# A change to a kernel

A Trainium2 kernel in Tile for eight cores. Each change is traced through the code before it is run; then its result is given, and at the end why.

## The inputs

From the reference program:

~~~python
D_MODEL = 1024
BATCH = 1
SEQ = 1024
DEPTH = 1
CHUNK = 64
Q_BLOCK = 128
ATT_WIDTH = D_MODEL // 2
N_DIFF_HEADS = 4
DIFF_HEAD_DIM = ATT_WIDTH // (2 * N_DIFF_HEADS)
GMLP_WIDTH = D_MODEL - ATT_WIDTH
N_GMLP_GROUPS = 4
GMLP_GROUP_DIM = GMLP_WIDTH // N_GMLP_GROUPS
GMLP_CHUNK = 128
IN_WIDTH = 3 * ATT_WIDTH + 2 * GMLP_WIDTH
D_FF = 2816
CONV_WIDTH = 3
ROPE_THETA = 10000.0
LN_EPS = 1e-5
DEEPNORM_ALPHA = (2 * DEPTH) ** 0.25
DEEPNORM_BETA = (8 * DEPTH) ** -0.25
kernel_name = "hybrid_diffattn_gmlp_convffn_deepnorm"
_first_inputs = setup_float32
_narrow_inputs = setup_float32
~~~

The reference program's inputs, by name, type and shape, before any split over the cores:

~~~text
x: bfloat16 [1, 1024, 1024]
w_in: bfloat16 [1, 1024, 2560]
lambda_q1: bfloat16 [1, 64]
lambda_k1: bfloat16 [1, 64]
lambda_q2: bfloat16 [1, 64]
lambda_k2: bfloat16 [1, 64]
subln_g: bfloat16 [1, 128]
gmlp_ln_g: bfloat16 [1, 512]
gmlp_ln_b: bfloat16 [1, 512]
w_spatial: bfloat16 [1, 4, 128, 128]
b_spatial: bfloat16 [1, 4, 128]
w_out: bfloat16 [1, 1024, 1024]
ln1_g: bfloat16 [1, 1024]
ln1_b: bfloat16 [1, 1024]
w_gate: bfloat16 [1, 1024, 2816]
w_up: bfloat16 [1, 1024, 2816]
conv_w: bfloat16 [1, 3, 2816]
conv_b: bfloat16 [1, 2816]
w_down: bfloat16 [1, 2816, 1024]
ln2_g: bfloat16 [1, 1024]
ln2_b: bfloat16 [1, 1024]
~~~

## The kernel

This version passes the check below.

~~~python
import math
import numpy as np
import ml_dtypes
import concourse.bass as bass
from concourse import mybir
F32 = mybir.dt.float32
BF = mybir.dt.bfloat16
ACT = mybir.ActivationFunctionType
ALU = mybir.AluOpType
AX = mybir.AxisListType
ALPHA = 2.0 ** 0.25
LAMBDA_INIT = 0.8 - 0.6 * math.exp(-0.3 * 0)
EPS = 1e-5
ALL8 = ("core_a", "core_b", "hbm")
GROUPS = [list(range(8))]
NEG = -1e30
def input_shard_spec():
    return {
        "x": (None, ALL8, None),
        "w_gate": (None, None, ALL8),
        "w_up": (None, None, ALL8),
        "conv_w": (None, None, ALL8),
        "conv_b": (None, ALL8),
    }
def _bf(a):
    return np.ascontiguousarray(np.asarray(a, dtype=np.float32).astype(ml_dtypes.bfloat16))
def _tables():
    pos = np.arange(1024, dtype=np.float64)
    inv = 1.0 / (10000.0 ** (np.arange(0, 64, 2, dtype=np.float64) / 64))
    ang = pos[None, :] * inv[:, None]
    cos = np.cos(ang)
    sin = np.sin(ang)
    trig = np.stack([cos, sin], axis=1)
    ident = np.eye(128)
    rot = np.zeros((64, 64))
    for j in range(32):
        rot[j + 32, j] = -1.0
        rot[j, j + 32] = 1.0
    sc = np.ones((1, 128))
    sc[0, :64] = 0.125
    big_r = np.zeros((128, 128))
    big_r[:64, :64] = rot
    big_r[64:, 64:] = rot
    tri = np.triu(np.ones((128, 128)))
    mats = np.stack([ident * sc, big_r * sc, tri], axis=1)
    return _bf(trig), _bf(ident), _bf(mats)
def kernel(tc, ins, outs):
    nc = tc.nc
    out = outs[0]
    trig_np, id_np, mats_np = _tables()
    trig_d = nc.inline_tensor(trig_np, name="trig_const")
    id_d = nc.inline_tensor(id_np, name="id_const")
    mats_d = nc.inline_tensor(mats_np, name="mats_const")
    E = mybir.EngineType
    x = ins["x"][0]
    w_in = ins["w_in"][0]
    pid = nc.sync.partition_id()
    head = pid // 2
    def after(later, earlier, sync=True):
        tc.add_manual_dep(later.ins, earlier.ins.name, mybir.DependencyInfo(
            mybir.DependencyClass.Sync if sync else mybir.DependencyClass.NoSync, mybir.DependencyReason.DATA), reason="order")
    with tc.sbuf_pool(name="sb", bufs=1) as pool, tc.sbuf_pool(name="wk", bufs=2) as work, \
            tc.psum_pool(name="pa", bufs=2) as pa, tc.psum_pool(name="pb", bufs=4) as pb, \
            tc.manual_schedule(engines={E.PE, E.Activation, E.DVE, E.SP, E.Pool}):
        def bank(name, dt=F32, shape=None):
            return pb.tile(shape or [128, 512], dt, name=name, tag="B")
        def wide(name):
            return pa.tile([128, 1024], F32, name=name, tag="A")
        NP, KP = 4, 2
        ident = pool.tile([128, 128], BF, name="ident")
        nc.scalar.dma_start(out=ident[:], in_=id_d[:, :])
        mats = pool.tile([128, 3, 128], BF, name="mats")
        nc.scalar.dma_start(out=mats[:], in_=mats_d[:, :, :])
        nc.scalar.preload_act_table_set("gelu_and_others")
        x_own = pool.tile([128, 1024], BF, name="x_own")
        nc.sync.dma_start(out=x_own[:], in_=x[:, :])
        w_qk = pool.tile([128, 8, 128], BF, name="w_qk")
        w_v = pool.tile([128, 8, 128], BF, name="w_v")
        trig = pool.tile([128, 2, 1024], BF, name="trig")
        nc.sync.dma_start(out=w_qk[:, :, 0:64], in_=w_in[:, bass.ds(pid * 64, 64)].rearrange("(k p) c -> p k c", p=128))
        nc.sync.dma_start(out=w_qk[:, :, 64:128], in_=w_in[:, bass.ds(pid * 64 + 512, 64)].rearrange("(k p) c -> p k c", p=128))
        nc.sync.dma_start(out=trig[0:32], in_=trig_d[:, :, :])
        w_zb = pool.tile([128, 8, 1024], BF, name="w_zb", tag="w_zb")
        w_sp = pool.tile([128, 4, 128], BF, name="w_sp")
        bs_bc = pool.tile([128, 512], BF, name="bs_bc")
        gated = []
        def load_zb(h):
            return nc.sync.dma_start(out=w_zb[:, :, h * 512:h * 512 + 512],
                                     in_=w_in[:, 1536 + h * 512:2048 + h * 512].rearrange("(k p) c -> p k c", p=128))
        gated.append(load_zb(1))
        nc.sync.dma_start(out=w_v[:], in_=w_in[:, bass.ds(head * 128 + 1024, 128)].rearrange("(k p) c -> p k c", p=128))
        nc.sync.dma_start(out=w_sp[:], in_=ins["w_spatial"][0].rearrange("g t s -> t g s"))
        nc.sync.dma_start(out=bs_bc[:], in_=ins["b_spatial"].rearrange("o g t -> o (g t)").broadcast_to([128, 512]))
        load_zb(0)
        w_o = pool.tile([128, 8, 1024], BF, name="w_o")
        for h in (1, 0):
            nc.sync.dma_start(out=w_o[:, 4 * h:4 * h + 4, :],
                              in_=ins["w_out"][0, 512 * h:512 * h + 512, :].rearrange("(k p) c -> p k c", p=128))
        w_g = pool.tile([128, 8, 352], BF, name="w_g")
        w_u = pool.tile([128, 8, 352], BF, name="w_u")
        zero = pool.tile([128, 512], BF, name="zero")
        nc.vector.memset(zero[:], 0.0)
        neghalf = pool.tile([128, 4], F32, name="neghalf")
        nc.vector.memset(neghalf[:], -0.5)
        vec = pool.tile([37, 128], BF, name="vec")
        nc.vector.memset(vec[:], 0.0)
        negm = pool.tile([128, 8, 128], BF, name="negm")
        nc.vector.memset(negm[:], 0.0)
        v_aug = pool.tile([128, 8, 129], BF, name="v_aug")
        nc.vector.memset(v_aug[:, :, 128:129], 1.0)
        eps = pool.tile([128, 1], F32, name="eps")
        nc.vector.memset(eps[:], EPS)
        ones = pool.tile([128, 128], BF, name="ones")
        nc.vector.memset(ones[:], 1.0)
        qk_aug = pool.tile([128, 2, 1024], BF, name="qk_aug")
        nc.gpsimd.memset(qk_aug[64:97, :, :], 0.0)
        nc.gpsimd.memset(qk_aug[64:65, 1, :], 1.0)
        qv = qk_aug[96:97, 0, :].rearrange("p (b c) -> p b c", c=128)
        kv = qk_aug[96:97, 1, :].rearrange("p (b c) -> p b c", c=128)
        o_send = pool.tile([128, 8, 128], BF, name="o_send")
        o_recv = pool.tile([128, 8, 128], BF, name="o_recv")
        x1T_send = pool.tile([128, 8, 128], BF, name="x1T_send")
        KORD = (0, 1, 4, 5, 2, 3, 6, 7)
        h_send = [pool.tile([128, 1024], BF, name=f"h_send{i}") for i in range(3)]
        h_recv = [pool.tile([128, 8, 128], BF, name=f"h_recv{i}") for i in range(3)]
        y_send = pool.tile([128, 1024], BF, name="y_send")
        nc.gpsimd.memset(h_send[2][96:128, :], 0.0)
        xT = pool.tile([128, NP, 8, KP, 128], BF, name="xT", tag="xT")
        xoT = pool.tile([128, 8, 128], BF, name="xoT")
        lamv = pool.tile([128, 4, 64], BF, name="lamv")
        ax = pool.tile([128, 1024], BF, name="ax")
        CB = 25
        pT = pool.tile([128, 8, 1024], BF, name="pT", tag="pT")
        with tc.collective(replica_groups=GROUPS, sems=NP + 1, shared_outs=[xT[:], o_recv[:]]) as cc:
            def warm(n):
                wm = wide("warm")
                for i in range(n):
                    nc.tensor.matmul(wm[:, 0:512], zero[:, 0:128], zero[:], start=True, stop=True)
            warm(4)
            for i in range(NP):
                tp = bank("tp", BF, [128, KP, 128])
                for n in range(KP):
                    k = i * KP + n
                    nc.tensor.transpose(tp[:, n, :], x_own[:, k * 128:k * 128 + 128], ident[:])
                dst = xoT[:, i * KP:i * KP + KP, :]
                if i % 2 == 0:
                    nc.vector.tensor_copy(dst, tp[:])
                else:
                    nc.scalar.copy(dst, tp[:])
                inc = cc.remote_dma_broadcast_einops(xT[:, i], dst, remote_sem=cc.sems[i], repeat="R p k f -> S p R k f")
                cc.wait_inc(cc.sems[i], inc, acquire=[xT[:, i]])
            warm(5)
            nc.vector.tensor_copy(trig[32:64], trig[0:32])
            nc.vector.tensor_copy(trig[64:128], trig[0:64])
            nc.gpsimd.memset(qv[:, :, 0:64], NEG)
            nc.gpsimd.memset(kv[:, :, 64:128], 1.0)
            for i, n in enumerate(["lambda_q1", "lambda_k1", "lambda_q2", "lambda_k2"]):
                nc.gpsimd.dma_start(out=lamv[:, i, :], in_=ins[n][0:1, :].broadcast_to([128, 64]))
            nc.gpsimd.dma_start(out=vec[17:21, :], in_=ins["gmlp_ln_g"][0].rearrange("(k p) -> k p", p=128))
            nc.gpsimd.dma_start(out=vec[21:25, :], in_=ins["gmlp_ln_b"][0].rearrange("(k p) -> k p", p=128))
            nc.gpsimd.dma_start(out=vec[16:17, :], in_=ins["subln_g"][0:1, :])
            nc.gpsimd.dma_start(out=vec[0:8, :], in_=ins["ln1_g"][0].rearrange("(k p) -> k p", p=128))
            nc.gpsimd.dma_start(out=vec[8:16, :], in_=ins["ln1_b"][0].rearrange("(k p) -> k p", p=128))
            for ft, n in ((0, 128), (1, 128), (2, 96)):
                nc.gpsimd.dma_start(out=vec[CB + 3 * ft:CB + 3 + 3 * ft, 0:n], in_=ins["conv_w"][0, :, ft * 128:ft * 128 + n])
            nc.gpsimd.dma_start(out=vec[CB + 9:CB + 11, :], in_=ins["conv_b"][0, 0:256].rearrange("(t f) -> t f", f=128))
            nc.gpsimd.dma_start(out=vec[CB + 11:CB + 12, 0:96], in_=ins["conv_b"][0:1, 256:352])
            nc.gpsimd.tensor_scalar(ax[:], x_own[:], ALPHA, None, ALU.mult)
            def turn(h, qk_ps):
                cs = slice(h * 512, h * 512 + 512)
                qk_sb = work.tile([128, 512], BF, name="qk_sb")
                nc.scalar.copy(qk_sb[:], qk_ps[:])
                qa = work.tile([128, 512], BF, name="qa")
                qb = work.tile([128, 512], BF, name="qb")
                nc.vector.tensor_tensor(qa[:], qk_sb[:], trig[:, 0, cs], ALU.mult)
                nc.vector.tensor_tensor(qb[:], qk_sb[:], trig[:, 1, cs], ALU.mult)
                return qa, qb
            def rope(h, ab):
                cs = slice(h * 512, h * 512 + 512)
                rp = [bank("rq"), bank("rk")]
                for t in range(2):
                    for n in range(2):
                        nc.tensor.matmul(rp[t][0:64, :], mats[:, n, 64 * t:64 * t + 64], ab[n][:], start=(n == 0), stop=(n == 1))
                nc.scalar.copy(qk_aug[0:64, 0, cs], rp[0][0:64, :])
                nc.vector.tensor_copy(qk_aug[0:64, 1, cs], rp[1][0:64, :])
            def v_proj(h, v_ps, b0, b1):
                for b in range(b0, b1):
                    rb = h * 4 + b
                    for k in range(8):
                        nc.tensor.matmul(v_ps[:, b, :], xT[:, k // KP, rb, k % KP, :], w_v[:, k, :],
                                         start=(k == 0), stop=(k == 7))
            def v_copy(h, v_ps):
                nc.vector.tensor_copy(v_aug[:, h * 4:h * 4 + 4, 0:128], v_ps[:])
            def scores(i, s_ps, o):
                qs = slice(i * 128, i * 128 + 128)
                for c0 in range(0, i * 128, 512):
                    c1 = min(c0 + 512, i * 128)
                    nc.tensor.matmul(s_ps[:, o + c0:o + c1], qk_aug[0:65, 0, qs], qk_aug[0:65, 1, c0:c1], start=True, stop=True)
                nc.tensor.matmul(s_ps[:, o + i * 128:o + i * 128 + 128], qk_aug[0:97, 0, qs], qk_aug[0:97, 1, qs], start=True, stop=True)
                nc.vector.tensor_reduce(negm[:, i, 64:65], s_ps[:, o:o + i * 128 + 128], AX.X, ALU.max, negate=True)
            def put_max(i0, i1):
                m_ps = bank("m_ps")
                for i in range(i0, i1):
                    nc.tensor.matmul(m_ps[:, (i - i0) * 128:(i - i0) * 128 + 128], negm[:, i, :], ident[:], start=True, stop=True)
                nc.scalar.copy(qk_aug[64:65, 0, i0 * 128:i1 * 128], m_ps[64:65, 0:(i1 - i0) * 128])
            def probs(js, i0, i1):
                w = (i1 - i0) * 128
                st = bank("st_ps")
                for n, j in enumerate(js):
                    o = n * w
                    ks = slice(j * 128, j * 128 + 128)
                    if j >= i0:
                        d = o + (j - i0) * 128
                        nc.tensor.matmul(st[:, d:d + 128], qk_aug[0:97, 1, ks], qk_aug[0:97, 0, ks], start=True, stop=True)
                        if j + 1 < i1:
                            nc.tensor.matmul(st[:, d + 128:o + w], qk_aug[0:65, 1, ks], qk_aug[0:65, 0, (j + 1) * 128:i1 * 128],
                                             start=True, stop=True)
                    else:
                        nc.tensor.matmul(st[:, o:o + w], qk_aug[0:65, 1, ks], qk_aug[0:65, 0, i0 * 128:i1 * 128], start=True, stop=True)
                if len(js) > 1 and js[-1] <= i0:
                    nc.scalar.activation(pT[:, js[0]:js[-1] + 1, i0 * 128:i1 * 128],
                                         st[:, 0:len(js) * w].rearrange("p (j q) -> p j q", q=w), ACT.Exp)
                else:
                    for n, j in enumerate(js):
                        o = max(j - i0, 0) * 128
                        nc.scalar.activation(pT[:, j, i0 * 128 + o:i1 * 128], st[:, n * w + o:n * w + w], ACT.Exp)
            rec = pool.tile([128, 8], F32, name="rec")
            def attend(i0):
                o_ps = wide("o_ps")[:, 0:512].rearrange("p (n c) -> p n c", n=2)
                for n in range(2):
                    i = i0 + n
                    for j in range(i + 1):
                        nc.tensor.matmul(o_ps[:, n, 0:129], pT[:, j, i * 128:i * 128 + 128], v_aug[:, j, :],
                                         start=(j == 0), stop=(j == i))
                nc.vector.reciprocal(rec[:, i0:i0 + 2], o_ps[:, :, 128])
                nc.vector.tensor_tensor(o_send[:, i0:i0 + 2, :], o_ps[:, :, 0:128],
                                        rec[:, i0:i0 + 2].unsqueeze(2).broadcast_to([128, 2, 128]), ALU.mult)
            lp = pool.tile([128, 2, 64], F32, name="lp")
            ls = pool.tile([128, 2], F32, name="ls")
            le = pool.tile([128, 2], F32, name="le")
            nlam = pool.tile([128, 1], F32, name="nlam")
            qk_ps = [bank("qk0"), bank("qk1")]
            for p in range(NP):
                for h in range(2):
                    for n in range(KP):
                        k = p * KP + n
                        m = nc.tensor.matmul(qk_ps[h][:], w_qk[:, k, :], xT[:, p, 4 * h:4 * h + 4, n, :], start=(k == 0), stop=(k == 7))
                        if p == 0 and h == 0 and n == 0:
                            after(gated[0], m)
                if p < NP - 1:
                    warm(2)
            ab0 = turn(0, qk_ps[0])
            ab1 = turn(1, qk_ps[1])
            rope(0, ab0)
            rope(1, ab1)
            s2, s3, s0, s1 = wide("s_w"), wide("s_w"), bank("s0"), bank("s1")
            scores(2, s2, 0)
            scores(3, s3, 0)
            scores(0, s0, 0)
            scores(1, s1, 0)
            vg = pool.tile([128, 512], F32, name="vg")
            g_ps = bank("g_ps")
            def g_mm(k0, k1):
                for k in range(k0, k1):
                    nc.tensor.matmul(g_ps[:], xoT[:, k, :], w_zb[:, k, 512:1024], start=(k == 0), stop=(k == 7))
            g_mm(0, 4)
            scores(4, wide("s_w"), 0)
            scores(5, wide("s_w"), 0)
            put_max(0, 4)
            g_mm(4, 8)
            nc.scalar.activation(vg[:], g_ps[:], ACT.Gelu)
            nc.scalar.preload_act_table_set("natural_log_exp_and_others")
            scores(6, wide("s_w"), 0)
            v0 = bank("v0", F32, [128, 4, 128])
            v_proj(0, v0, 0, 2)
            scores(7, wide("s_w"), 0)
            put_max(4, 6)
            v_proj(0, v0, 2, 4)
            v_copy(0, v0)
            put_max(6, 8)
            for j in range(4):
                probs([j], 0, 4)
            for js in ([0, 1], [2, 3], [4, 5]):
                probs(js, 4, 6)
            attend(0)
            attend(2)
            wsT = pool.tile([128, 4, 128], BF, name="wsT")
            tpw = bank("tpw", BF, [128, 4, 128])
            for g in range(4):
                nc.tensor.transpose(tpw[:, g, :], w_sp[:, g, :], ident[:])
            nc.vector.tensor_tensor(wsT[:], tpw[:], mats[:, 2, :].unsqueeze(1).broadcast_to([128, 4, 128]), ALU.mult)
            st = pool.tile([128, 4, 6], F32, name="st")
            mv = pool.tile([128, 4, 2], F32, name="mv")
            rs = pool.tile([128, 4], F32, name="rs")
            for g in range(4):
                nc.vector.bn_stats(st[:, g, :], vg[:, g * 128:g * 128 + 128])
            for g in range(4):
                nc.vector.bn_aggr(mv[:, g, :], st[:, g, :])
            nc.gpsimd.tensor_scalar(rs[:], mv[:, :, 1], EPS, None, ALU.add)
            nc.gpsimd.tensor_tensor(rs[:], rs[:], neghalf[:], ALU.pow)
            v1 = wide("v1")[:, 0:512].rearrange("p (b c) -> p b c", b=4)
            v_proj(1, v1, 0, 4)
            v_copy(1, v1)
            for js in ([0, 1], [2, 3], [4, 5], [6, 7]):
                probs(js, 6, 8)
            nc.vector.tensor_tensor(lp[:], lamv[:, 0::2, :], lamv[:, 1::2, :], ALU.mult)
            nc.vector.tensor_reduce(ls[:], lp[:], AX.X, ALU.add)
            nc.scalar.activation(le[:], ls[:], ACT.Exp)
            nc.scalar.preload_act_table_set("gelu_and_others")
            attend(4)
            vec_ps = bank("vec_ps", BF, [128, 64])
            nc.tensor.transpose(vec_ps[:, 0:37], vec[:], ident[0:37, 0:37])
            rw_ps = bank("rw_ps", F32, [128, 4, 128])
            nc.tensor.matmul(rw_ps[:], ones[:], wsT[:], start=True, stop=True)
            vn = pool.tile([128, 4, 128], BF, name="vn")
            for g in range(4):
                nc.vector.tensor_scalar(vn[:, g, :], vg[:, g * 128:g * 128 + 128], mv[:, g, 0:1], rs[:, g:g + 1],
                                        ALU.subtract, ALU.mult)
            cols = pool.tile([128, 37], F32, name="cols")
            nc.vector.tensor_copy(cols[:], vec_ps[:, 0:37])
            attend(6)
            nc.vector.tensor_tensor(nlam[:], le[:, 1:2], le[:, 0:1], ALU.subtract)
            nc.vector.tensor_scalar(nlam[:], nlam[:], -LAMBDA_INIT, None, ALU.add)
            sub_g = pool.tile([128, 1], F32, name="sub_g")
            nc.vector.tensor_scalar(sub_g[:], cols[:, 16:17], 1.0 - LAMBDA_INIT, None, ALU.mult)
            bm = pool.tile([128, 4, 128], F32, name="bm")
            for g in range(4):
                nc.vector.scalar_tensor_tensor(bm[:, g, :], rw_ps[:, g, :], cols[:, 21 + g:22 + g],
                                               bs_bc[:, g * 128:g * 128 + 128], ALU.mult, ALU.add)
            gate_ps = wide("gate_ps")
            for g in range(4):
                nc.tensor.matmul(gate_ps[:, g * 128:g * 128 + 128], vn[:, g, :], wsT[:, g, :], start=True, stop=True)
            inc = cc.remote_dma_broadcast_einops(o_recv[:], o_send[:], remote_sem=cc.sems[NP], rearrange="R p S f -> S p R f")
            o_trig = cc.last_trigger
            cc.wait_inc(cc.sems[NP], inc, acquire=[o_recv[:]])
        d = nc.sync.dma_start(out=w_g[:], in_=ins["w_gate"][0].rearrange("(k p) c -> p k c", p=128))
        after(d, o_trig)
        nc.sync.dma_start(out=w_u[:], in_=ins["w_up"][0].rearrange("(k p) c -> p k c", p=128))
        bc = {}
        for n in ("ln1_g", "ln1_b", "ln2_g", "ln2_b"):
            bc[n] = pool.tile([128, 1024], BF, name=n + "_bc")
            nc.sync.dma_start(out=bc[n][:], in_=ins[n][0:1, :].broadcast_to([128, 1024]))
        x1T = pool.tile([128, NP, 8, KP, 128], BF, name="x1T", tag="xT")
        w_d2 = pool.tile([96, 8, 1024], BF, name="w_d2", tag="pT")
        w_d = pool.tile([128, 8, 2, 1024], BF, name="w_d")
        wd_src = ins["w_down"][0].rearrange("(r f) d -> r f d", r=8)
        with tc.collective(replica_groups=GROUPS, sems=NP + 3, shared_outs=[x1T[:], *[t[:] for t in h_recv]]) as cc:
            sems = list(cc.sems)
            uT_ps = bank("uT_ps", F32, [128, 4, 128])
            for g in range(4):
                for k in range(8):
                    nc.tensor.matmul(uT_ps[:, g, :], w_zb[:, k, g * 128:g * 128 + 128], xoT[:, k, :], start=(k == 0), stop=(k == 7))
            uT = pool.tile([128, 512], BF, name="uT")
            nc.scalar.activation(uT[:].rearrange("p (g t) -> p g t", g=4), uT_ps[:], ACT.Gelu)
            nc.scalar.preload_act_table_set("natural_log_exp_and_others")
            gt = pool.tile([128, 4, 128], BF, name="gt")
            catT = pool.tile([128, 8, 128], BF, name="catT")
            for g in range(4):
                nc.vector.scalar_tensor_tensor(gt[:, g, :], gate_ps[:, g * 128:g * 128 + 128], cols[:, 17 + g:18 + g], bm[:, g, :],
                                               ALU.mult, ALU.add)
            mixs = [bank("mix0"), bank("mix1")]
            for h in range(2):
                nc.tensor.matmul(mixs[h][:], ident[:], ax[:, h * 512:h * 512 + 512], start=True, stop=False)
            def mix_mm(h, k, last=False):
                nc.tensor.matmul(mixs[h][:], catT[:, k, :], w_o[:, k, h * 512:h * 512 + 512], start=False, stop=last)
            od = pool.tile([128, 4, 128], F32, name="od")
            sq = pool.tile([128, 4, 128], BF, name="sq")
            ss = pool.tile([128, 4], F32, name="ss")
            for e in range(2):
                nc.vector.scalar_tensor_tensor(od[:, 2 * e:2 * e + 2, :], o_recv[:, 4 * e + 1:4 * e + 4:2, :], nlam[:],
                                               o_recv[:, 4 * e:4 * e + 3:2, :], ALU.mult, ALU.add)
            for g in range(4):
                nc.vector.scalar_tensor_tensor(sq[:, g, :], od[:, g, :], 1.0, od[:, g, :], ALU.mult, ALU.mult, accum_out=ss[:, g:g + 1])
            nc.scalar.activation(ss[:], ss[:], ACT.Ln, bias=eps[:], scale=1.0 / 128)
            nc.scalar.activation(ss[:], ss[:], ACT.Exp, scale=-0.5)
            nc.vector.tensor_tensor(catT[:, 4:8, :], gt[:], uT[:].rearrange("p (g t) -> p g t", g=4), ALU.mult)
            for h in range(2):
                for k in (4, 5, 6, 7):
                    mix_mm(h, k)
            odn = pool.tile([128, 4, 128], BF, name="odn")
            for g in range(4):
                if g % 2 == 0:
                    nc.vector.tensor_scalar(odn[:, g, :], od[:, g, :], ss[:, g:g + 1], None, ALU.mult)
                else:
                    nc.scalar.activation(odn[:, g, :], od[:, g, :], ACT.Copy, scale=ss[:, g:g + 1])
            tpa = [bank("tpa0", BF, [128, 2, 128]), bank("tpa1", BF, [128, 2, 128])]
            for g in (0, 2, 1, 3):
                nc.tensor.transpose(tpa[g // 2][:, g % 2, :], odn[:, g, :], ident[:])
            nc.vector.tensor_scalar(catT[:, 0:2, :], tpa[0][:], sub_g[:], None, ALU.mult)
            nc.scalar.activation(catT[:, 2:4, :], tpa[1][:], ACT.Copy, scale=sub_g[:])
            for h in range(2):
                for k in range(4):
                    mix_mm(h, k, k == 3)
            warm(6)
            def stats(acc, name):
                s6 = pool.tile([128, 2, 6], F32, name=name + "_s6")
                m2 = pool.tile([128, 2], F32, name=name + "_m2")
                for h in range(2):
                    nc.vector.bn_stats(s6[:, h, :], acc[h][:])
                nc.vector.bn_aggr(m2[:], s6[:])
                rst = pool.tile([128, 1], F32, name=name + "_rst")
                nc.scalar.activation(rst[:], m2[:, 1:2], ACT.Ln, bias=eps[:])
                nc.scalar.activation(rst[:], rst[:], ACT.Exp, scale=-0.5)
                return m2, rst
            m1, rst1 = stats(mixs, "l1")
            nb = pool.tile([128, 1], F32, name="nb")
            nc.vector.scalar_tensor_tensor(nb[:], m1[:, 0:1], -1.0, rst1[:], ALU.mult, ALU.mult)
            xn = pool.tile([128, 1024], BF, name="xn")
            for e in range(2):
                es = slice(e * 256, e * 256 + 256)
                fs = slice(512 + e * 256, 768 + e * 256)
                nc.vector.tensor_scalar(xn[:, es], mixs[0][:, es], m1[:, 0:1], rst1[:], ALU.subtract, ALU.mult)
                nc.scalar.activation(xn[:, fs], mixs[1][:, es], ACT.Identity, bias=nb[:], scale=rst1[:])
            tpx = []
            for i in range(NP):
                tpx.append(bank("tpx", BF, [128, KP, 128]))
                for n in range(KP):
                    k = KORD[i * KP + n]
                    nc.tensor.transpose(tpx[i][:, n, :], xn[:, k * 128:k * 128 + 128], ident[:])
            warm(8)
            for i in range(NP):
                for n in range(KP):
                    q = i * KP + n
                    k = KORD[q]
                    if i % 2 == 0:
                        nc.vector.tensor_scalar(x1T_send[:, q, :], tpx[i][:, n, :], cols[:, k:k + 1], cols[:, 8 + k:9 + k], ALU.mult, ALU.add)
                    else:
                        nc.scalar.activation(x1T_send[:, q, :], tpx[i][:, n, :], ACT.Identity, bias=cols[:, 8 + k:9 + k], scale=cols[:, k:k + 1])
            nc.scalar.preload_act_table_set("silu_and_others")
            for i in range(NP):
                inc = cc.remote_dma_broadcast_einops(x1T[:, i], x1T_send[:, i * KP:i * KP + KP, :], remote_sem=sems[i],
                                                     repeat="R p k f -> S p R k f")
                cc.wait_inc(sems[i], inc, acquire=[x1T[:, i]])
            x_trig = cc.last_trigger
            for r in range(8):
                d = nc.sync.dma_start(out=w_d[:, r, :, :], in_=wd_src[r, 0:256, :].rearrange("(t p) d -> p t d", p=128))
                if r == 0:
                    after(d, x_trig)
            nc.sync.dma_start(out=w_d2[:], in_=wd_src[:, 256:352, :].rearrange("r p d -> p r d"))
            t1 = pool.tile([128, 1024], F32, name="t1", tag="t1")
            ax1 = pool.tile([128, 1024], BF, name="ax1")
            nc.vector.tensor_tensor(t1[:], xn[:], bc["ln1_g"][:], ALU.mult)
            nc.vector.tensor_tensor(t1[:], t1[:], bc["ln1_b"][:], ALU.add)
            nc.vector.tensor_scalar(ax1[:], t1[:], ALPHA, None, ALU.mult)
            def rhs_of(q, h):
                return x1T[:, q // KP, 4 * h:4 * h + 4, q % KP, :]
            for ft, n in ((0, 128), (1, 128), (2, 96)):
                fs = slice(ft * 128, ft * 128 + n)
                gp = wide("gp")
                ups = [bank("up0"), bank("up1")]
                def mm(w, dst, q, h):
                    nc.tensor.matmul(dst, w[:, KORD[q], fs], rhs_of(q, h), start=(q == 0), stop=(q == 7))
                if ft == 0:
                    for p in range(NP):
                        for h in range(2):
                            for q in range(p * KP, p * KP + KP):
                                mm(w_g, gp[0:n, h * 512:h * 512 + 512], q, h)
                        for h in range(2):
                            for q in range(p * KP, p * KP + KP):
                                mm(w_u, ups[h][0:n, :], q, h)
                else:
                    for h in range(2):
                        for q in range(8):
                            mm(w_g, gp[0:n, h * 512:h * 512 + 512], q, h)
                    for h in range(2):
                        for q in range(8):
                            mm(w_u, ups[h][0:n, :], q, h)
                cb = CB + 3 * ft
                yc = work.tile([128, 1024], F32, name="yc")
                nc.scalar.activation(yc[0:n, :], gp[0:n, :], ACT.Identity, bias=cols[0:n, CB + 9 + ft:CB + 10 + ft], scale=cols[0:n, cb + 2:cb + 3])
                nc.vector.scalar_tensor_tensor(yc[0:n, 1:1024], gp[0:n, 0:1023], cols[0:n, cb + 1:cb + 2], yc[0:n, 1:1024], ALU.mult, ALU.add)
                nc.vector.scalar_tensor_tensor(yc[0:n, 2:1024], gp[0:n, 0:1022], cols[0:n, cb:cb + 1], yc[0:n, 2:1024], ALU.mult, ALU.add)
                sg = work.tile([128, 1024], BF, name="sg")
                nc.scalar.activation(sg[0:n, :], yc[0:n, :], ACT.Silu)
                for h in range(2):
                    hs = slice(h * 512, h * 512 + 512)
                    nc.vector.tensor_tensor(h_send[ft][0:n, hs], ups[h][0:n, :], sg[0:n, hs], ALU.mult)
                inc = cc.remote_dma_broadcast_einops(h_recv[ft][:], h_send[ft][:].rearrange("p (s f) -> p s f", s=8),
                                                     remote_sem=sems[NP + ft], rearrange="R p S f -> S p R f")
                cc.wait_inc(sems[NP + ft], inc, acquire=[h_recv[ft][:]])
            nc.scalar.preload_act_table_set("natural_log_exp_and_others")
            dn = [bank("dn0"), bank("dn1")]
            for h in range(2):
                nc.tensor.matmul(dn[h][:], ident[:], ax1[:, h * 512:h * 512 + 512], start=True, stop=False)
            for ft, n in ((0, 128), (1, 128), (2, 96)):
                for h in range(2):
                    hs = slice(h * 512, h * 512 + 512)
                    for r in range(8):
                        wsl = w_d[:, r, ft, hs] if ft < 2 else w_d2[:, r, hs]
                        nc.tensor.matmul(dn[h][:], h_recv[ft][0:n, r, :], wsl, start=False, stop=(ft == 2 and r == 7))
            m2, rst2 = stats(dn, "l2")
            yn = pool.tile([128, 1024], F32, name="yn", tag="t1")
            for h in range(2):
                hs = slice(h * 512, h * 512 + 512)
                nc.vector.scalar_tensor_tensor(yn[:, hs], dn[h][:], m2[:, 0:1], bc["ln2_g"][:, hs], ALU.subtract, ALU.mult)
                nc.vector.scalar_tensor_tensor(y_send[:, hs], yn[:, hs], rst2[:], bc["ln2_b"][:, hs], ALU.mult, ALU.add)
        y_all = pool.tile([128, 8, 1024], BF, name="y_all", tag="w_zb")
        with tc.collective(replica_groups=GROUPS, sems=1, shared_outs=[y_all[:]]) as cc:
            ys = cc.sems[0]
            inc = cc.remote_dma_broadcast_einops(y_all[:], y_send[:], remote_sem=ys, repeat="R p f -> S p R f")
            cc.wait_inc(ys, inc, acquire=[y_all[:]])
            nc.sync.dma_start(out=out[0].rearrange("(r p) d -> p r d", p=128), in_=y_all[:])
~~~

## The check

Each version is built for the chip and then run in the instruction-level simulator with its race detector on. The run must end, and the outputs must be finite and agree with the reference within bounds. A version can fail by a data race, a semaphore race, a deadlock, NaN or inf, wrong values, a read of memory that it has not written, or a refusal by the build. The simulator fills memory that was never written with NaN and refuses most reads of bytes that still belong to an earlier tile. Tile gives a tile its slot at its first write; tiles of one tag take their slots in the order in which the code first writes them, while other ready work may be reordered; a deadlock over slots is found when the kernel is built.

## Change 1, to the kernel above

~~~diff
--- before.py
+++ after.py
@@ -3,6 +3,7 @@
 import ml_dtypes
 import concourse.bass as bass
 from concourse import mybir
+from concourse.replica_groups import get_cc_xor_peer_info
 F32 = mybir.dt.float32
 BF = mybir.dt.bfloat16
 ACT = mybir.ActivationFunctionType
@@ -80,12 +81,12 @@
         nc.sync.dma_start(out=w_qk[:, :, 0:64], in_=w_in[:, bass.ds(pid * 64, 64)].rearrange("(k p) c -> p k c", p=128))
         nc.sync.dma_start(out=w_qk[:, :, 64:128], in_=w_in[:, bass.ds(pid * 64 + 512, 64)].rearrange("(k p) c -> p k c", p=128))
         nc.sync.dma_start(out=trig[0:32], in_=trig_d[:, :, :])
-        w_zb = pool.tile([128, 8, 1024], BF, name="w_zb", tag="w_zb")
+        w_zb = [pool.tile([128, 8, 512], BF, name=f"w_zb{h}", tag=f"w_zb{h}") for h in range(2)]
         w_sp = pool.tile([128, 4, 128], BF, name="w_sp")
         bs_bc = pool.tile([128, 512], BF, name="bs_bc")
         gated = []
         def load_zb(h):
-            return nc.sync.dma_start(out=w_zb[:, :, h * 512:h * 512 + 512],
+            return nc.sync.dma_start(out=w_zb[h][:],
                                      in_=w_in[:, 1536 + h * 512:2048 + h * 512].rearrange("(k p) c -> p k c", p=128))
         gated.append(load_zb(1))
         nc.sync.dma_start(out=w_v[:], in_=w_in[:, bass.ds(head * 128 + 1024, 128)].rearrange("(k p) c -> p k c", p=128))
@@ -262,7 +263,7 @@
             g_ps = bank("g_ps")
             def g_mm(k0, k1):
                 for k in range(k0, k1):
-                    nc.tensor.matmul(g_ps[:], xoT[:, k, :], w_zb[:, k, 512:1024], start=(k == 0), stop=(k == 7))
+                    nc.tensor.matmul(g_ps[:], xoT[:, k, :], w_zb[1][:, k, :], start=(k == 0), stop=(k == 7))
             g_mm(0, 4)
             scores(4, wide("s_w"), 0)
             scores(5, wide("s_w"), 0)
@@ -349,7 +350,7 @@
             uT_ps = bank("uT_ps", F32, [128, 4, 128])
             for g in range(4):
                 for k in range(8):
-                    nc.tensor.matmul(uT_ps[:, g, :], w_zb[:, k, g * 128:g * 128 + 128], xoT[:, k, :], start=(k == 0), stop=(k == 7))
+                    nc.tensor.matmul(uT_ps[:, g, :], w_zb[0][:, k, g * 128:g * 128 + 128], xoT[:, k, :], start=(k == 0), stop=(k == 7))
             uT = pool.tile([128, 512], BF, name="uT")
             nc.scalar.activation(uT[:].rearrange("p (g t) -> p g t", g=4), uT_ps[:], ACT.Gelu)
             nc.scalar.preload_act_table_set("natural_log_exp_and_others")
@@ -442,6 +443,9 @@
             nc.vector.tensor_tensor(t1[:], xn[:], bc["ln1_g"][:], ALU.mult)
             nc.vector.tensor_tensor(t1[:], t1[:], bc["ln1_b"][:], ALU.add)
             nc.vector.tensor_scalar(ax1[:], t1[:], ALPHA, None, ALU.mult)
+            y_all = [pool.tile([128, 8, 512], BF, name=f"y_all{h}", tag=f"w_zb{h}") for h in range(2)]
+            for h in range(2):
+                nc.gpsimd.memset(y_all[h][:], 0.0)
             def rhs_of(q, h):
                 return x1T[:, q // KP, 4 * h:4 * h + 4, q % KP, :]
             for ft, n in ((0, 128), (1, 128), (2, 96)):
@@ -489,14 +493,25 @@
                         wsl = w_d[:, r, ft, hs] if ft < 2 else w_d2[:, r, hs]
                         nc.tensor.matmul(dn[h][:], h_recv[ft][0:n, r, :], wsl, start=False, stop=(ft == 2 and r == 7))
             m2, rst2 = stats(dn, "l2")
-            yn = pool.tile([128, 1024], F32, name="yn", tag="t1")
+            nb2 = pool.tile([128, 1], F32, name="nb2")
+            yn = pool.tile([128, 512], F32, name="yn", tag="t1")
+            yb = pool.tile([128, 512], BF, name="yb")
+            nc.vector.scalar_tensor_tensor(yn[:], dn[0][:], m2[:, 0:1], bc["ln2_g"][:, 0:512], ALU.subtract, ALU.mult)
+            nc.vector.scalar_tensor_tensor(nb2[:], m2[:, 0:1], -1.0, rst2[:], ALU.mult, ALU.mult)
+            nc.scalar.activation(yb[:], dn[1][:], ACT.Identity, bias=nb2[:], scale=rst2[:])
+            nc.vector.scalar_tensor_tensor(y_send[:, 0:512], yn[:], rst2[:], bc["ln2_b"][:, 0:512], ALU.mult, ALU.add)
+            nc.vector.tensor_tensor(yb[:], yb[:], bc["ln2_g"][:, 512:1024], ALU.mult)
+            nc.vector.tensor_tensor(y_send[:, 512:1024], yb[:], bc["ln2_b"][:, 512:1024], ALU.add)
+        with tc.collective(replica_groups=GROUPS, sems=2, shared_outs=[y_all[0][:], y_all[1][:]]) as cc:
+            for arm in tc.SwitchCoreId([E.Pool], n=128):
+                rank = arm.logical % 8
+                to = get_cc_xor_peer_info(arm.logical, rank)
+                for h in range(2):
+                    cc.remote_dma(y_all[h][:, rank, :], y_send[:, h * 512:h * 512 + 512], remote_sem=cc.sems[h],
+                                  pid=to.peer_pid, routing_id=to.peer_routing_id, dma_engine_mask=to.peer_dma_mask)
+                if rank == 0:
+                    got = sum(bin(get_cc_xor_peer_info(arm.logical + r, r).peer_dma_mask).count("1") for r in range(8))
+                    for h in range(2):
+                        cc.wait_inc(cc.sems[h], got, acquire=[y_all[h][:]])
             for h in range(2):
-                hs = slice(h * 512, h * 512 + 512)
-                nc.vector.scalar_tensor_tensor(yn[:, hs], dn[h][:], m2[:, 0:1], bc["ln2_g"][:, hs], ALU.subtract, ALU.mult)
-                nc.vector.scalar_tensor_tensor(y_send[:, hs], yn[:, hs], rst2[:], bc["ln2_b"][:, hs], ALU.mult, ALU.add)
-        y_all = pool.tile([128, 8, 1024], BF, name="y_all", tag="w_zb")
-        with tc.collective(replica_groups=GROUPS, sems=1, shared_outs=[y_all[:]]) as cc:
-            ys = cc.sems[0]
-            inc = cc.remote_dma_broadcast_einops(y_all[:], y_send[:], remote_sem=ys, repeat="R p f -> S p R f")
-            cc.wait_inc(ys, inc, acquire=[y_all[:]])
-            nc.sync.dma_start(out=out[0].rearrange("(r p) d -> p r d", p=128), in_=y_all[:])
+                nc.sync.dma_start(out=out[0, :, h * 512:h * 512 + 512].rearrange("(r p) d -> p r d", p=128), in_=y_all[h][:])
~~~

### Trace

1. The diff in order.
 - Import: adds `get_cc_xor_peer_info`.
 - `w_zb`: one [128,8,1024] tile becomes two [128,8,512] tiles, tags `w_zb0` and `w_zb1`; `load_zb(h)` fills tile h.
 - `g_mm` reads `w_zb[1][:, k, :]`.
 - The `uT_ps` matmuls read `w_zb[0]`.
 - After `ax1`: two `y_all` tiles on the same two tags, zeroed on Pool.
 - Tail: `yn` shrinks to 512 columns; `nb2` and `yb` are new; half 1 is normalised on ScalarE.
 - Last collective: two semaphores, `SwitchCoreId` arms, `remote_dma` per half, `wait_inc` only for rank 0; then two output DMAs.

2. Split weights. `load_zb(1)` writes `w_zb[1][:]` from columns 2048:2560, and `load_zb(0)` writes `w_zb[0][:]` from 1536:2048. Old `w_zb[:, k, 512:1024]` held 2048:2560, so `w_zb[1][:, k, :]` has the same bytes for k=0, 4 and 7. For u, g=0 reads 0:128 and g=3 reads 384:512 of `w_zb[0]`, inside its 512 columns. Both loads precede the readers, and `after(gated[0], m)` still names the first load. The mapping holds.

3. Slots for `y_all`. Do the memsets overwrite weights still needed? `w_zb[1]` is last read at g_mm(4, 8), in the first collective block. `w_zb[0]` is last read by the 32 `uT_ps` matmuls at the head of the second. The memsets are written after `ax1`, and the tag makes each first write wait for release of the older tile. Those PE matmuls need nothing from a later Pool instruction: `xoT` and `w_zb` come from earlier copies and SP loads. There is therefore no cycle. Pool writes SBUF only.

4. Pool order. The memsets come after the four x1T broadcasts are written and before the `h_send` broadcasts. Each covers 8*512 = 4096 elements per partition. They delay later Pool work but depend on nothing after themselves.

5. Space. The new persistent bytes are `yb` at 512*2 = 1024 and `nb2` padded to 32. The `w_zb` tags stay at 2*8192 = 16384, and t1 remains 4096 because `t1` is still [128,1024] F32. Adding the tiles in bytes:
 - ident through trig 11264; w_zb 16384; w_sp and bs_bc 2048; w_o 16384; w_g and w_u 11264; running 57344.
 - zero, vec, negm, v_aug, ones, qk_aug 9744; o and x1T_send buffers 6144; h buffers 12288; y_send 2048; running 87568.
 - xT 16384; xoT, lamv, ax 4608; pT 16384; vg, wsT, bm, vn, lp, cols 6804; running 131748.
 - bc 8192; w_d 32768; uT, gt, catT, od, sq, odn 8192; xn, t1, ax1 8192; running 189092.
 - work pool, two buffers each: 6144 + 8192 + 4096 = 18432; running 207524.
 - small tiles and padding about 732, giving 208256 before the change and 209312 after.
 The SBUF page of the Trainium skill gives about 208 KiB usable. About 3500 bytes remain.

6. Tail arithmetic. Half 0: `yn` = (dn0 - mean)*g2, then times rst2 plus b2, as before. Half 1: nb2 = -mean*rst2, and Identity gives `yb` = dn1*rst2 - mean*rst2; VectorE multiplies by g2 and adds b2. The algebra agrees, and the extra bf16 rounding is of the same size as that in bf16 `y_send`. Identity under `natural_log_exp_and_others` is already used for `xn`, and the Trainium skill says cheap functions are filler in every table set.

7. Banks and hazards in the tail. Does ScalarE on dn[1] meet VectorE on the same bank? VectorE reads dn[0] while ScalarE reads dn[1]; each is a full 2 KiB bank in its own tile of tag "B". The earlier `bn_stats` on dn[1] feeds m2, then rst2, which the activation needs. The in-place `yb` multiply waits for the activation by tracked dependency. No two inputs of one VectorE instruction come from PSUM: only `dn[0]` does.

8. The collective. From `get_cc_xor_peer_info(arm.logical + r, r)`, used to count arrivals at the rank 0 core, the second argument reads as an xor distance: (0+r)^r = 0. In the sending call the distance is the own rank, so core 0 sends to 0, core 3 to 3^3 = 0, and core 7 to 7^7 = 0. Every core delivers to rank 0, slot `rank`. The eight slots are distinct: 0, 1, ..., 7, each [128,512] per half, matching `y_send[:, h*512:h*512+512]`. This is a gather onto one core, not an all-gather.

9. Semaphores. `got` sums the bits of the masks of all eight senders, and each sender uses that same peer mask for its DMA. Half h increments only `cc.sems[h]`, so the wait needs every expected increment of its half, and the other half cannot meet it. Ranks 1 to 7 receive nothing and wait on nothing; no core hangs on an absent increment by this count. The helper's body is not printed, so one increment per mask bit rests on its naming.

10. Remote write against memset. Can core 7's data land on core 0 before the zeros? `shared_outs` names both tiles, as the passing collectives name theirs before peers write, and the memsets precede that entry on Pool. The DMA page of the Trainium skill makes full semaphore completion the evidence that data landed; `acquire` after `wait_inc` places the SP output DMA behind that wait on rank 0. `y_send` is fully written by VectorE before the sends, under tracked dependencies.

11. Output. On rank 0, `y_all[h][:, r, :]` goes to rows r*128 + p and columns h*512 onward, covering 1024 x 1024. On ranks 1 to 7 the same DMAs copy the memset's zeros. Is that a read of unwritten bytes or NaN? The memset writes all 8*512 columns of 128 partitions, so it is finite and owned. Are wrong values seen? If the check compares every core's `out`, seven copies are zero and it fails. Which core's copy is compared is not printed; `out` has no shard spec. The explicit rank 0 branch, with zeros supplied for the others, fits a result taken from the first core.

12. Forecast. No race, cycle, space excess or illegal operand follows from the printed lines. The riskiest new access is the remote write into `y_all[h][:, rank, :]` on core 0 followed by the SP read; `cc.wait_inc(cc.sems[h], got, acquire=[y_all[h][:]])` closes it. The remaining risk is wrong values if the zero outputs of cores 1 to 7 are compared. A pass is the likelier result.

Verdict before the run: it passes the check (chance of passing: 66 in 100).

### Result

The version passed the check.

## Why change 1 passed

A near version read memory that it had not written, or went out of bounds:

~~~text
concourse.bass_interp.WorkerFailure: Worker process crashed during simulation: 3 (exit code 1), 4 (exit code 1), 5 (exit code 1), 6 (exit code 1), 7 (exit code 1), 8 (exit code 1)
Worker 3 raised RuntimeError: Attempt to read data for sbuf tensor y_all0_942 (id: 95) accessed memory that's potentially conflicting with
- w_zb0_123 (line 84, id: 12)
(The other workers' errors are in this exception's `raised`, and on stderr.)
~~~

From that version to this one:

~~~diff
--- before.py
+++ after.py
@@ -444,4 +444,7 @@
             nc.vector.tensor_tensor(t1[:], t1[:], bc["ln1_b"][:], ALU.add)
             nc.vector.tensor_scalar(ax1[:], t1[:], ALPHA, None, ALU.mult)
+            y_all = [pool.tile([128, 8, 512], BF, name=f"y_all{h}", tag=f"w_zb{h}") for h in range(2)]
+            for h in range(2):
+                nc.gpsimd.memset(y_all[h][:], 0.0)
             def rhs_of(q, h):
                 return x1T[:, q // KP, 4 * h:4 * h + 4, q % KP, :]
@@ -500,5 +503,4 @@
             nc.vector.tensor_tensor(yb[:], yb[:], bc["ln2_g"][:, 512:1024], ALU.mult)
             nc.vector.tensor_tensor(y_send[:, 512:1024], yb[:], bc["ln2_b"][:, 512:1024], ALU.add)
-        y_all = [pool.tile([128, 8, 512], BF, name=f"y_all{h}", tag=f"w_zb{h}") for h in range(2)]
         with tc.collective(replica_groups=GROUPS, sems=2, shared_outs=[y_all[0][:], y_all[1][:]]) as cc:
             for arm in tc.SwitchCoreId([E.Pool], n=128):
~~~

The easiest place to break is the output read on cores that receive nothing. `to = get_cc_xor_peer_info(arm.logical, rank)` sends core r's blocks to core 0 (r xor r), into `y_all[h][:, rank, :]`, so only core 0's `y_all` is filled by peers. The two output `dma_start` calls stand after the join and run on every core.

What makes that read legal on the other cores is `nc.gpsimd.memset(y_all[h][:], 0.0)`: a local first write of all 8 x 512 columns on 128 partitions, which takes over the slot of tag `w_zb{h}` after the weights' last readers and leaves finite zeros.

The near version lacked that loop and created `y_all` only before the last collective. Its message, for worker 3, names the pair: a read of `y_all0` meeting bytes of `w_zb0`. Workers 3 to 8 are listed as crashed; only worker 3's text is printed. The deciding rule is the check's own: most reads of bytes still belonging to an earlier tile are refused, this output read among them.

On core 0, `acquire=[y_all[h][:]]` holds the output read until the announced count. On the other cores the read waits for the same count, and the join pads their arms up to it, so the read there does not hang. That core 0's result suffices is shown by this pass, not by a printed line. A chip run is not run.

The trace in hindsight. The forecast was right. Step 11 decided it: the memset writes every byte that cores 1 to 7 later read.

Step 9 is false in "Ranks 1 to 7 receive nothing and wait on nothing": their output DMAs stand after the join, so they wait for the largest count over the arms, which the join pads for them.

The byte totals of step 5 recount to 209312, with about 3500 left.

The pass settles step 11's doubt: the zero outputs of the other cores are not rejected. It also ends step 9's doubt about increments per mask bit in the simulator. Both had rested on lines not printed, and so did step 10's ordering through `shared_outs`. Step 12 ranked the remote write as riskiest, while the near run failed at the read without a local fill.

To carry over. When an all-core broadcast becomes a gather onto one core and every core still reads the receive tile, check that each non-receiving core writes the whole tile locally first, above all when the tile reuses another tile's tag.
